# A change to a kernel

A Trainium2 kernel in raw Bass. Each change is traced through the code before it is run; then its result is given, and at the end why.

## The inputs

From the reference program:

~~~python
D_MODEL = 1024
BATCH = 1
SEQ = 1024
DEPTH = 1
DEC_BATCH = 1
DEC_SEQ = 32
PAST_LEN = 512
CHUNK = 64
D_MIX = D_MODEL
D_CONV = D_MIX // 2
CONV_W = 3
N_HEADS = 8
HEAD_DIM = (D_MIX - D_CONV) // N_HEADS
N_KV_HEADS = 2
GROUP = N_HEADS // N_KV_HEADS
IDX_HEADS = 8
IDX_DIM = 64
TOPK_MAX = 256
Q_BLOCK = 128
N_MEM = 256
MEM_HEADS = 4
MEM_HEAD_DIM = D_MODEL // MEM_HEADS
D_FF = 2816
ALPHA = (2.0 * DEPTH) ** 0.25
BETA = (8.0 * DEPTH) ** -0.25
LN_EPS = 1e-5
MIX_SPLITS = (D_CONV, D_CONV, D_CONV, N_HEADS * HEAD_DIM, N_KV_HEADS * HEAD_DIM,
              N_KV_HEADS * HEAD_DIM, IDX_HEADS * IDX_DIM, IDX_DIM, IDX_HEADS)
D_MIX_IN = sum(MIX_SPLITS)
kernel_name = "hybrid_conv_dsa_streaming_step"
_drawn_inputs = setup_inputs
def setup_inputs(seed: int = 0) -> dict:
    key = jax.random.key(seed)
    ks = iter(jax.random.split(key, 40))
    f32 = jnp.float32
    def nrm(shape, scale=1.0):
        return jax.random.normal(next(ks), shape, f32) * scale
    def gain():
        return 1.0 + nrm((DEPTH, D_MODEL), 0.05)
    def bias():
        return nrm((DEPTH, D_MODEL), 0.02)
    return {
        "x_prompt": nrm((BATCH, SEQ, D_MODEL)),
        "x_sample": nrm((DEC_BATCH, DEC_SEQ, D_MODEL)),
        "cache_conv": nrm((DEPTH, DEC_BATCH, CONV_W - 1, D_CONV)),
        "cache_k": nrm((DEPTH, DEC_BATCH, PAST_LEN, N_KV_HEADS, HEAD_DIM)),
        "cache_v": nrm((DEPTH, DEC_BATCH, PAST_LEN, N_KV_HEADS, HEAD_DIM)),
        "cache_idx_k": nrm((DEPTH, DEC_BATCH, PAST_LEN, IDX_DIM)),
        "cache_mem_k": nrm((DEPTH, DEC_BATCH, N_MEM, MEM_HEADS, MEM_HEAD_DIM)),
        "cache_mem_v": nrm((DEPTH, DEC_BATCH, N_MEM, MEM_HEADS, MEM_HEAD_DIM)),
        "mem_prompt": nrm((BATCH, N_MEM, D_MODEL)),
        "ffn1_gate": nrm((DEPTH, D_MODEL, D_FF), D_MODEL ** -0.5),
        "ffn1_up": nrm((DEPTH, D_MODEL, D_FF), D_MODEL ** -0.5),
        "ffn1_down": nrm((DEPTH, D_FF, D_MODEL), BETA * D_FF ** -0.5),
        "ln1_g": gain(), "ln1_b": bias(),
        "w_mix_in": nrm((DEPTH, D_MODEL, D_MIX_IN), D_MODEL ** -0.5),
        "conv_w": nrm((DEPTH, CONV_W, D_CONV), CONV_W ** -0.5),
        "w_mix_out": nrm((DEPTH, D_MIX, D_MODEL), BETA * D_MIX ** -0.5),
        "ln2_g": gain(), "ln2_b": bias(),
        "w_mem_q": nrm((DEPTH, D_MODEL, MEM_HEADS * MEM_HEAD_DIM), D_MODEL ** -0.5),
        "w_mem_k": nrm((DEPTH, D_MODEL, MEM_HEADS * MEM_HEAD_DIM), D_MODEL ** -0.5),
        "w_mem_v": nrm((DEPTH, D_MODEL, MEM_HEADS * MEM_HEAD_DIM), D_MODEL ** -0.5),
        "w_mem_o": nrm((DEPTH, MEM_HEADS * MEM_HEAD_DIM, D_MODEL), BETA * D_MODEL ** -0.5),
        "ln3_g": gain(), "ln3_b": bias(),
        "ffn2_gate": nrm((DEPTH, D_MODEL, D_FF), D_MODEL ** -0.5),
        "ffn2_up": nrm((DEPTH, D_MODEL, D_FF), D_MODEL ** -0.5),
        "ffn2_down": nrm((DEPTH, D_FF, D_MODEL), BETA * D_FF ** -0.5),
        "ln4_g": gain(), "ln4_b": bias(),
    }
def setup_inputs(seed=0):
    import zlib
    import numpy as np
    out = dict(_drawn_inputs(seed))
    spreads = {}
    factors = {'ln2_b': 2.865, 'ln3_b': 2.827, 'ln4_b': 2.93}
    for name, (base, spread) in spreads.items():
        noise = np.random.default_rng([zlib.crc32(name.encode()), seed]).standard_normal(out[name].shape)
        drawn = base * np.exp(spread * noise) if base else spread * noise
        out[name] = __import__('jax').numpy.asarray(drawn.astype(out[name].dtype))
    for name, factor in factors.items():
        out[name] = (out[name] * factor).astype(out[name].dtype)
    return out
~~~

## The kernel

This version passes the check below. Parts that the changes do not touch are left out, as marked.

~~~python
from contextlib import ExitStack
import concourse.bass as bass
from concourse import mybir
F32 = mybir.dt.float32
F32R = mybir.dt.float32r
ALU = mybir.AluOpType
ACT = mybir.ActivationFunctionType
AX_X = mybir.AxisListType.X
P = 128
D = 1024
KD = D // P
F = 2816
SEQ = 1024
DEC = 32
PAST = 512
HALF = SEQ // 2
SKEYS = PAST + DEC
# ... lines 18 to 20 left out
N_MEM = 256
DCONV = 512
KC = DCONV // P
GC = HALF + DEC
# ... lines 25 to 31 left out
CUT = -2.5e38
FAR = -1.0e30
# ... lines 34 to 40 left out
        self.index = index
        self.sample = index == 1
# ... lines 43 to 45 left out
        self.half_tiles = [[0, 1], [2, 3] + ([4] if self.sample else [])]
    def stat_cols(self, h):
        return [min(self.tiles[t][0], self.cols - P) for t in self.half_tiles[h]]
GROUPS = [Group(0), Group(1)]
def score_tiles(g):
    if not g.sample:
        return [(2, 128, 384, 32), (3, 128, 512, 32)]
    return [(t, 128, 128 * (5 + t), 32) for t in range(4)] + [(4, DEC, SKEYS, (SKEYS // 4) // 8)]
def att_tiles(g):
    return [(t, col, rows, SKEYS if rows == DEC else 128 * (4 * g.index + t + 1))
            for t, (col, rows) in enumerate(g.tiles)]
def key_chunks(keys):
    n = (keys + 511) // 512
    return [(k * (keys // n), keys // n) for k in range(n)]
def idx_jobs(g):
# ... lines 61 to 68 stand in the diff
_at = 0
for _g in GROUPS:
    for _t, _r, _n, _k in score_tiles(_g):
        SCORE_AT[(_g.index, _t)] = _at
        _at += _n
SCORE_COLS = _at
# ... lines 75 to 92 left out
        self.p, self.tile, self.name, self.j, self.g, self.half = p, tile, name, j, g, half
        self.nk, self.rows = nk, rows
        self.slot = p % 2
        self.turn = p // 2
        self.col, self.w = (0, g.cols if g else N_MEM) if half is None else g.halves[half]
# ... lines 98 to 116 left out
    def add(self, tile, name, j, g, half, nk, rows=P):
# ... lines 118 to 168 left out
def norm_strands(made, following, norm, alpha):
    last = [pr for pr in made if pr.half == 1][-4:]
    for h, four in ((0, last), (1, [pr for pr in following if pr.half == 0][:4])):
        def at(i, where, *steps):
# ... lines 173 to 188 left out
    for (h, q), at in starts.items():
# ... lines 190 to 193 left out
    for half in (0, 1):
# ... lines 195 to 197 left out
def make_plan():
# ... lines 199 to 202 left out
    def front(g, norm):
# ... lines 204 to 234 left out
        jobs = idx_jobs(g)
# ... lines 236 to 281 left out
        pr.last = pr.tile in seen
# ... lines 283 to 288 left out
MS_AT, MO_AT = {}, {}
# ... lines 290 to 297 left out
ATT_AT = {0: 0, 1: len(att_jobs(GROUPS[0]))}
# ... lines 299 to 307 left out
def encoder_step(nc, ins, outs):
    ctx = ExitStack()
    with ctx:
        at = [(nc.sbuf_base + 31) // 32 * 32]
        def region(size):
            start = at[0]
            at[0] += (size + 31) // 32 * 32
            return start
        def place(name, shape, dtype, offset):
            return nc.alloc_sbuf_tensor_at(name, shape, dtype, offset=offset)
# ... lines 318 to 324 left out
        HH = place("HH", [P, KD, GC], F32R, r_hh)
        HL = place("HL", [P, KD, GC], F32R, r_hl)
# ... lines 327 to 329 left out
        YCL = place("YCL", [P, KC, GC], F32R, r_hl + KC * GC * 4)
        QIS = place("QIS", [P, HEADS, GC], F32R, r_y)
        QA0 = place("QA0", [P, KC, GC], F32, r_hh)
        PT = place("PT", [P, 8, 4, P], F32, r_xl)
        QM = place("QM", [P, KD, GC], F32, r_hh)
# ... lines 335 to 337 left out
        r_kpa = region(SEQ * 4)
        KPA = place("KPA", [P, SEQ], F32, r_kpa)
        MH = place("MH", [P, KD, N_MEM], F32R, r_kpa)
# ... lines 341 to 349 stand in the diff
        r_kip = region(SEQ * 4)
        KIP = place("KIP", [P, SEQ], F32, r_kip)
        CK = place("CK", [P, 4, 192], F32, r_kip)
        KIS = place("KIS", [P, SKEYS], F32, region(SKEYS * 4))
        r_sc = region(SCORE_COLS * 4)
        SC = place("SC", [P, SCORE_COLS], F32, r_sc)
        QA1 = place("QA1", [P, KC, GC], F32, r_kip)
        assert r_kip + KC * GC * 4 <= r_sc + 4 * SCORE_AT[1, 0]
        MVT = place("MVT", [P, KD, N_MEM], F32, r_sc)
        CMKT = place("CMKT", [P, KD, N_MEM], F32, r_sc + 8192)
        MKTS = place("MKTS", [P, KD, N_MEM], F32, r_sc)
# ... lines 361 to 367 left out
        KVT = place("KVT", [P, 3, GC], F32, r_a)
        PTM = place("PTM", [P, 2, 2, 288], F32, r_a)
        PM = place("PM", [P, 2, 2, N_MEM], F32, r_a + 4608)
        KIC = place("KIC", [P, 2, SEQ], F32R, r_a)
        RB = place("RB", [P, 2, 512], F32, r_hh + KC * GC * 4)
        KISC = place("KISC", [P, 2, SKEYS], F32R, r_hh + KC * GC * 4 + 4096)
# ... lines 374 to 397 left out
        MSQ = place("MSQ", [P, 3], F32, region(32))
        VAR = place("VAR", [P, 3], F32, region(32))
# ... lines 400 to 406 stand in the diff
        TAILP = place("TAILP", [P, KC, 2], F32, region(32))
        TAILS = place("TAILS", [P, KC, 2], F32, region(32))
# ... lines 409 to 424 left out
        TR = ctx.enter_context(nc.psum_tensor("TR", [P, 2, 1024], F32))
        spill_q = [nc.dram_tensor(f"spill_q{i}", [P, KC, GC], F32, kind="Internal").ap() for i in range(2)]
# ... lines 427 to 430 left out
        def sem(name):
            return ctx.enter_context(nc.semaphore(name))
        def sems(name, n=2):
            return [sem(f"{name}{i}") for i in range(n)]
        raw_loaded = sems("raw_loaded")
        hi_split = sem("hi_split")
        lo_split = sem("lo_split")
        product = sem("product")
        product_read = sems("product_read")
        pe_end, act_end, dve_end, pool_end = sem("pe_end"), sem("act_end"), sem("dve_end"), sem("pool_end")
        consts, masks = sem("consts"), sem("masks")
# ... lines 442 to 448 stand in the diff
        xt_stored = sems("xt_stored")
        yt_loaded = sems("yt_loaded")
        yout_stored = sems("yout_stored")
        tails_stored = sem("tails_stored")
        back_done, back_hi, back_lo = sem("back_done"), sem("back_hi"), sem("back_lo")
        first_hi, first_lo = sem("first_hi"), sem("first_lo")
        late_scaled, late_ready = sem("late_scaled"), sem("late_ready")
        residual = sem("residual")
        fwd_done, fwd_read = sem("fwd_done"), sem("fwd_read")
# ... lines 458 to 475 left out
        var_ready, rstd_ready, xt_ready = sem("var_ready"), sem("rstd_ready"), sem("xt_ready")
        multiplied, hidden_hi, hidden_lo = sem("multiplied"), sem("hidden_hi"), sem("hidden_lo")
        added = sem("added")
        dve_step = sem("dve_step")
        tok_done, tok_read = sem("tok_done"), sem("tok_read")
        tok_stored = sems("tok_stored")
        yc_hi, yc_lo = sem("yc_hi"), sem("yc_lo")
        keys_hi, keys_lo = sem("keys_hi"), sem("keys_lo")
        query_hi, query_lo = sem("query_hi"), sem("query_lo")
        idx_done, relu_done, idx_added = sem("idx_done"), sem("relu_done"), sem("idx_added")
        s_done, nm_ready, exp_done, p_ready = sem("s_done"), sem("nm_ready"), sem("exp_done"), sem("p_ready")
        pt_done, pt_read = sem("pt_done"), sem("pt_read")
        o_done, o_hi, o_lo = sem("o_done"), sem("o_hi"), sem("o_lo")
        ms_done, ms_top, ms_exp, mp_ready = sem("ms_done"), sem("ms_top"), sem("ms_exp"), sem("mp_ready")
        mt_done, mt_read = sem("mt_done"), sem("mt_read")
        mo_done, mo_hi = sem("mo_done"), sem("mo_hi")
        mo_lo = sems("mo_lo")
        gb_loaded, ck_loaded, mem_loaded = sem("gb_loaded"), sem("ck_loaded"), sem("mem_loaded")
# ... lines 494 to 497 left out
        def in_psum(pr):
            start = pr.parts[0][0]
            return LIN[0:pr.rows, pr.slot, start:start + pr.w]
        def cols(pr):
            return slice(pr.col, pr.col + pr.w)
        def spread(h, w):
            return TR[:, 0, 512 * h:512 * h + w]
        def pieces_before(g, a):
            earlier = sum(len(p) for p in turn_pieces(GROUPS[0])) if g.sample else 0
# ... lines 507 to 512 stand in the diff
            return 2 if g.sample else 3
        def weights_of(g, a):
            return PR1[1 - a % 8 // 4][:, a % 4, :] if g.sample else PR0[:, a % 8, :]
        def turn_bank(c):
            return (TR[:, 0, 0:512], TR[:, 0, 512:1024], TR[:, 1, 512:1024])[c % 3]
        def bank(k):
            return TR[:, (k % 4) // 2, 512 * (k % 2):512 * (k % 2) + 512]
        def mean_of(h, w):
            return TR[:, 1, 512 * h:512 * h + w]
# ... lines 522 to 559 left out
        def _(pe):
# ... lines 561 to 565 left out
            def linear(prs):
                for pr in prs:
                    if pr.first:
                        pe.wait_ge(lo_split, pr.tile + 1)
                    if pr.turn:
                        pe.wait_ge(product_read[pr.slot], pr.turn)
                lead = prs[0]
# ... lines 573 to 578 left out
                if opens and lead.half == 1:
                    pe.wait_ge(back_lo, LOAD_AT[lead.g.index] + len(lead.g.tiles))
                for c in range(lead.nk):
                    if opens and lead.half == 0 and c % 4 == 0:
                        if c:
                            pe.wait_ge(back_lo, LOAD_AT[lead.g.index] + 2)
                        else:
                            pe.wait_ge(first_lo, 2 * lead.g.index + 2)
                    if c == 4:
                        middle(lead)
                    if c == 6 and len(prs) == 2:
                        middle(prs[1])
                    if lead.name == "mixout" and lead.j == 0:
                        if c == 0:
                            pe.wait_ge(conv_lo_back, 16 * lead.g.index + 16)
# ... lines 594 to 600 stand in the diff
                        low_wait(pe, lead.half, lead.after_norm, c)
                    if lead.name == "memo" and lead.j == 0:
                        if lead.g.sample and lead.half:
                            pe.wait_ge(mo_lo[1], 8 + 5 * (c // 4 + 1))
                        else:
                            pe.wait_ge(mo_lo[lead.half], 8 * lead.g.index + c + 1)
                    for pr in prs:
                        for wt, x in ((WH, hi), (WH, lo), (WL, hi)):
                            for out, col, w in pr.parts:
                                last = pe.matmul(LIN[0:pr.rows, pr.slot, out:out + w], wt[:, pr.tile % RING, c, 0:pr.rows],
# ... lines 611 to 619 left out
            def middle(pr):
                if pr.norm is not None and pr.j == 1:
                    if pr.norm == 0:
                        pe.wait_ge(pt_read, 7)
# ... lines 624 to 648 left out
            def memory_step(g, h, q, step):
                parts = memory_parts(g, h)
                s0, o0 = MS_AT[g.index, h, q], MO_AT[g.index, h, q]
# ... lines 652 to 673 left out
                def values(o):
                    pe.wait_ge(mt_read, s0 + len(parts))
                    k = 4 * (4 * g.index + MEMORY_UNITS.index((h, q))) + o - 2
                    if k >= 0:
                        before = MEMORY_UNITS[k // 4 % 4]
                        pe.wait_ge(mo_lo[before[0]], lows_after(GROUPS[k // 16], *before, k % 4))
                    for mb in range(2):
                        last = pe.matmul(LIN[:, o % 2, 512:768], MV[:, mb, (4 * q + o) * P:(4 * q + o + 1) * P],
                                         PTM[:, mb, o // 2, 0:256], start=(mb == 0), stop=(mb == 1))
                    last.then_inc(mo_done, 1)
# ... lines 684 to 739 left out
            def index_job(g, a):
                t, rows, k0, w, h = idx_jobs(g)[a]
                k = IDX_AT[g.index] + a
                kmat = KISC if rows == DEC else KIC
# ... lines 744 to 818 left out
            for s, (name, g, products) in enumerate(PLAN.segments):
# ... lines 820 to 836 left out
                elif name == "att":
                    s0, o0 = ATT_AT[g.index], ATT_AT[g.index] // 4
                    jobs = att_jobs(g)
                    def scores(p):
                        t, col, rows, keys, kvg, hh = jobs[2 * p]
                        if 2 * p >= ahead(g):
                            pe.wait_ge(nm_ready, s0 + 2 * p + 2 - ahead(g))
                        if not g.sample:
                            pe.wait_ge(queries_loaded, 16)
                        else:
                            pe.wait_ge(next_queries, 16)
# ... lines 848 to 864 stand in the diff
                        for i, (k0, n) in enumerate(turn_pieces(g)[a]):
                            c = pieces_before(g, a) + i
                            pe.wait_ge(pt_read, 7 + max(c - 2, 0))
                            for kb in range(0, n, P):
                                w = min(P, n - kb)
                                last = pe.transpose(turn_bank(c)[0:w, kb:kb + rows],
                                                    weights_of(g, a)[0:rows, k0 + kb:k0 + kb + w], ident[0:rows, 0:rows])
                            last.then_inc(pt_done, 1)
                    def values(q):
                        t, col, rows, keys, kvg, _ = jobs[4 * q]
# ... lines 875 to 888 stand in the diff
                    for p in range(early_pairs(g)):
                        scores(p)
                    for n in range(len(jobs) // 2):
# ... lines 892 to 894 left out
                        if n + early_pairs(g) < len(jobs) // 2:
                            scores(n + early_pairs(g))
                        if n % 2 == 0 and n:
                            values(n // 2 - 1)
# ... lines 899 to 905 stand in the diff
        def _(act):
            moves = [0]
# ... lines 908 to 912 left out
            def move(dst, src):
                act.dma_start(dst, src).then_inc(moved, 16)
                moves[0] += 16
            def all_moved():
                act.wait_ge(moved, moves[0])
            def split_hi(n, after=None):
# ... lines 919 to 924 left out
                act.activation(WH[:, n % RING, 0:nk, 0:width], WRAW[:, n % 2, 0:nk, 0:width], ACT.Copy).then_inc(hi_split, 1)
# ... lines 926 to 928 left out
            def from_feature(b, col, rows, hi):
                act.wait_ge(back_done, b + 1)
                src = TR[:, b % 2, :].rearrange("p (d t) -> p d t", d=KD)[:, :, 0:rows]
                act.activation(hi[:, :, col:col + rows], src, ACT.Copy).then_inc(back_hi, 1)
            def from_feature_part(b, col, part):
# ... lines 934 to 936 left out
                act.activation(XH[:, 4 * part:4 * part + 4, col:col + P], src, ACT.Copy).then_inc((first_hi, back_hi)[part], 1)
# ... lines 938 to 984 left out
            def memory_step(g, h, q, step):
                parts = memory_parts(g, h)
                s0, o0 = MS_AT[g.index, h, q], MO_AT[g.index, h, q]
# ... lines 988 to 1005 left out
                def out_hi(o):
                    act.wait_ge(mo_done, o0 + o + 1)
                    c0 = g.halves[h][0]
                    act.activation(HH[:, 4 * q + o, c0:c0 + 256], LIN[:, o % 2, 512:768], ACT.Copy).then_inc(mo_hi, 1)
# ... lines 1010 to 1026 left out
                if step == 6 and len(parts) == 3:
                    act.wait_ge(mo_done, o0 + 5)
                    act.activation(HH[:, 4 * q:4 * q + 4, HALF:HALF + DEC],
                                   TR[:, 0, 512:512 + 4 * DEC].rearrange("p (o t) -> p o t", o=4), ACT.Copy).then_inc(mo_hi, 1)
            def tokens(g, t):
# ... lines 1032 to 1039 left out
                act.activation(WI[0:rows, t, :], bank(k)[0:rows, 320:328], ACT.Copy, scale=WI_SCALE).then_inc(tok_read, 1)
# ... lines 1041 to 1054 left out
            def key_rows(g, kind, b):
                c0 = g.index * HALF
                j = 0 if kind == "index" else 1
                pr = [pr for pr in PLAN.products if pr.name == "mix" and pr.g is g and pr.j == j and pr.half == 1][0]
                act.wait_ge(product_read[pr.slot], pr.turn + 1)
                if kind == "index":
                    move(KIP[b:b + 64, c0:c0 + HALF], KVT[0:64, 0, 0:HALF])
                    if g.sample:
# ... lines 1063 to 1070 stand in the diff
                        move(KSA[:, PAST:SKEYS], KVT[:, 1, HALF:])
            def spill_residual(g, h):
                c0, w = g.halves[h]
                act.wait_ge(x_hi[h], KD * (g.index + 1))
                act.dma_start(spill_y[g.index][:, :, c0:c0 + w], Y[:, :, c0:c0 + w]).then_inc(y_spilled, 16)
            def spill_queries(g):
                for pr in [pr for pr in PLAN.products if pr.name == "mix" and pr.g is g and pr.kind == "q"]:
                    act.wait_ge(product_read[pr.slot], pr.turn + 1)
                act.dma_start(spill_q[g.index][:, :, 0:g.cols], QX[:, 0:KC, 0:g.cols]).then_inc(queries_spilled, 16)
# ... lines 1080 to 1093 left out
            def index_job(g, a):
                t, rows, k0, w, h = idx_jobs(g)[a]
# ... lines 1096 to 1103 left out
            def memory_turn(k):
                act.wait_ge(pt_done, k + 1)
                act.activation((MKTOK if k < 2 else MV)[:, k % 2, :], TR[:, k % 2, :], ACT.Copy).then_inc(pt_read, 1)
                if k % 2:
                    act.wait_ge(pt_read, k + 1)
# ... lines 1109 to 1114 left out
            def cached_memory(k):
                act.wait_ge(pt_done, k + 5)
                act.activation(CMKT[:, 4 * k:4 * k + 4, :].rearrange("p a b -> p (a b)"), TR[:, k, :], ACT.Copy)\
                    .then_inc(pt_read, 1)
                if k == 1:
                    act.wait_ge(pt_read, 6)
                    move(mem_keys[:, :, :], CMKT[:, :, :])
            def cached_keys():
                act.wait_ge(pt_done, 7)
# ... lines 1124 to 1131 stand in the diff
                if kind == "norm":
                    norm_step(*what)
                elif kind == "memory":
# ... lines 1135 to 1143 left out
                elif kind == "index keys":
                    all_moved()
                    keys = HALF * (current[0].index + 1)
                    act.activation(KIC[:, 0, 0:keys], KIP[:, 0:keys], ACT.Copy).then_inc(keys_hi, 1)
                elif kind == "sample keys":
                    act.wait_ge(query_lo, 2 * HEADS)
                    act.activation(KISC[:, 0, :], KIS[:, :], ACT.Copy).then_inc(keys_hi, 1)
# ... lines 1151 to 1156 left out
                elif kind == "first queries":
                    act.wait_ge(queries_spilled, 32)
                    act.dma_start(QA0[:, :, 0:HALF], spill_q[0][:, :, 0:HALF]).then_inc(queries_loaded, 16)
# ... lines 1160 to 1273 left out
            for s, (name, g, products) in enumerate(PLAN.segments):
# ... lines 1275 to 1330 left out
                elif name == "att":
                    s0, o0 = ATT_AT[g.index], ATT_AT[g.index] // 4
                    jobs = att_jobs(g)
                    def exponent(a):
                        t, col, rows, keys, kvg, hh = jobs[a]
                        q = a % 8
                        act.wait_ge(nm_ready, s0 + a + 1)
                        pr = weights_of(g, a)[0:rows, 0:keys]
                        act.activation(pr, pr, ACT.Exp, bias=NMA[0:rows, q:q + 1], scale=-1.0,
                                       accum_out=RSA[0:rows, q:q + 1]).then_inc(exp_done, 1)
                    def out_hi(q):
                        t, col, rows, keys, kvg, _ = jobs[4 * q]
# ... lines 1343 to 1353 stand in the diff
                            depth = min(n, P)
                            blocks = slice(k0 // P, (k0 + n + P - 1) // P)
                            src = turn_bank(c).rearrange("p (k q) -> p k q", q=P)[0:depth, 0:(n + P - 1) // P, 0:rows]
                            act.activation(PT[0:depth, blocks, slot, 0:rows], src, ACT.Copy).then_inc(pt_read, 1)
# ... lines 1358 to 1361 left out
                    for a in range(len(jobs)):
                        if a + more < len(jobs):
                            exponent(a + more)
# ... lines 1365 to 1371 stand in the diff
        @block.vector
        def _(dve):
            steps = [0]
# ... lines 1375 to 1390 left out
            def low_part_of(b, col, part):
# ... lines 1392 to 1394 left out
                dve.tensor_tensor(lo, src, hi.bitcast(F32), ALU.subtract).then_inc((first_lo, back_lo)[part], 1)
            def first_of(b):
                return b + 1 if b < MEM_AT else b - LOAD_AT[1] + 3
            def first_lows(n):
                while lows[0] < min(n, NT):
# ... lines 1400 to 1402 left out
                    dve.tensor_tensor(WL[:, k % RING, 0:nk, 0:width], WRAW[:, k % 2, 0:nk, 0:width],
                                      WH[:, k % RING, 0:nk, 0:width].bitcast(F32), ALU.subtract).then_inc(lo_split, 1)
                    lows[0] += 1
            lows = [0]
            def index_query(g, h):
                lo, c0 = 64 * (h % 2), g.tiles[score_tiles(g)[0][0]][0]
                dve.wait_ge(query_hi, HEADS * g.index + h + 1)
                dve.tensor_tensor(QIS[64 - lo:128 - lo, h, c0:g.cols], QX[lo:lo + 64, 4 + h // 2, c0:g.cols],
                                  QIS[lo:lo + 64, h, c0:g.cols].bitcast(F32), ALU.subtract).then_inc(query_lo, 1)
            def index_job(g, a):
                t, rows, k0, w, h = idx_jobs(g)[a]
                k = IDX_AT[g.index] + a
                sc = SC[0:rows, SCORE_AT[(g.index, t)] + k0:SCORE_AT[(g.index, t)] + k0 + w]
# ... lines 1416 to 1428 left out
            def select(g):
                tiles = score_tiles(g)
                for k in range(0, len(tiles), 2):
                    pair = tiles[k:k + 2]
                    keys_of = [SC[0:rows, SCORE_AT[(g.index, t)]:SCORE_AT[(g.index, t)] + keys] for t, rows, keys, _ in pair]
                    with dve.Fori(0, pair[0][3]):
                        for i, sc in enumerate(keys_of):
                            dve.max(M8[0:pair[i][1], i, :], sc)
                        dve.drain()
                        for i, sc in enumerate(keys_of):
# ... lines 1439 to 1445 stand in the diff
                dve.wait_ge(fwd_done, k + 1)
                for h in range(2):
# ... lines 1448 to 1455 left out
                dve.scalar_tensor_tensor(buf[0:rows, q, :], src, MVAR[0:rows, q, 0:1], GB[0:rows, 0, :],
                                         ALU.subtract, ALU.mult).then_inc(fwd_read, 1)
# ... lines 1458 to 1461 left out
                dve.scalar_tensor_tensor(buf[0:rows, q, :], buf[0:rows, q, :], RSTD[0:rows, q:q + 1], GB[0:rows, 1, :],
                                         ALU.mult, ALU.add).then_inc(xt_ready, 1)
# ... lines 1464 to 1536 left out
            def memory_step(g, h, q, step):
                parts = memory_parts(g, h)
                s0, o0 = MS_AT[g.index, h, q], MO_AT[g.index, h, q]
# ... lines 1540 to 1554 left out
                def out_lo(o):
                    c0 = g.halves[h][0]
                    dve.wait_ge(mo_hi, o0 + o + 1)
                    dve.tensor_tensor(HL[:, 4 * q + o, c0:c0 + 256], LIN[:, o % 2, 512:768],
                                      HH[:, 4 * q + o, c0:c0 + 256].bitcast(F32), ALU.subtract).then_inc(mo_lo[h], 1)
# ... lines 1560 to 1668 left out
            for s, (name, g, products) in enumerate(PLAN.segments):
# ... lines 1670 to 1692 left out
                elif name == "att":
                    s0, o0 = ATT_AT[g.index], ATT_AT[g.index] // 4
                    jobs = att_jobs(g)
                    def peak(a):
                        t, col, rows, keys, kvg, hh = jobs[a]
                        q = a % 8
                        if (g.index, t) in SCORE_AT:
                            at_ = SCORE_AT[(g.index, t)]
                            mask = SC[0:rows, at_:at_ + keys]
# ... lines 1702 to 1707 stand in the diff
                                dve.wait_ge(tok_stored[i], 48 * ((k + 1 - i) // 2))
                        if g.sample and a == 4:
                            dve.wait_ge(added, ADDED_AT[2, 1])
                        if a >= 8:
                            dve.wait_ge(pt_done, 7 + pieces_before(g, a - 7))
                        dve.tensor_tensor_reduce(
                            weights_of(g, a)[0:rows, 0:keys], score_place(g, a)[0:rows, 0:keys], mask,
                            -ATT_SCALE, 3.0e38, ALU.add, ALU.min, NMA[0:rows, q:q + 1]).then_inc(nm_ready, 1)
                    def out_lo(q):
                        t, col, rows, keys, kvg, _ = jobs[4 * q]
# ... lines 1718 to 1723 stand in the diff
                    def shares(p):
                        _, _, rows, keys, _, _ = jobs[2 * p]
                        q = 2 * p % 8
                        dve.wait_ge(exp_done, s0 + 2 * p + 2)
                        link(dve.reciprocal(RRA[0:rows, q:q + 2], RSA[0:rows, q:q + 2]))
                        for a in (2 * p, 2 * p + 1):
                            pr = weights_of(g, a)[0:rows, 0:keys]
                            dve.tensor_scalar(pr, pr, RRA[0:rows, a % 8:a % 8 + 1], None, ALU.mult).then_inc(p_ready, 1)
                    pairs, early = len(jobs) // 2, early_pairs(g)
# ... lines 1733 to 1738 left out
                    for n in range(pairs):
                        if n + early < pairs:
                            peak(2 * (n + early))
                            peak(2 * (n + early) + 1)
                        if n + 1 < pairs:
# ... lines 1744 to 1750 stand in the diff
        def _(pool):
            def begin(s):
                if barriers(s) and s not in JOINED:
# ... lines 1754 to 1756 left out
            def split_lo(n):
# ... lines 1758 to 1761 left out
                pool.tensor_tensor(WL[:, n % RING, 0:nk, 0:width], WRAW[:, n % 2, 0:nk, 0:width],
                                   WH[:, n % RING, 0:nk, 0:width].bitcast(F32), ALU.subtract).then_inc(lo_split, 1)
            pool.memset(ident[:, :], 0.0).then_inc(consts, 1)
            pool.memset(DM[:, :], 0.0).then_inc(consts, 1)
# ... lines 1766 to 1768 left out
            pool.memset(DM[0:CHUNK, 256 - CHUNK:256], FAR).then_inc(masks, 1)
# ... lines 1770 to 1776 left out
            def move(dst, src):
                pool.dma_start(dst, src).then_inc(spilled, 16)
                moves[0] += 16
# ... lines 1780 to 1823 left out
            def consume_ffn(pr):
                if pr.kind == "up":
                    pool.wait_ge(product_read[pr.slot], pr.turn + 1)
                    pool.tensor_tensor(FP_[:, cols(pr)], FG[:, 0, cols(pr)], FG[:, 1, cols(pr)], ALU.mult).then_inc(multiplied, 1)
# ... lines 1828 to 1830 left out
                    pool.tensor_tensor(HL[:, pr.f, cols(pr)], FP_[:, cols(pr)], HH[:, pr.f, cols(pr)].bitcast(F32),
                                       ALU.subtract).then_inc(hidden_lo, 1)
                    pool.wait_ge(hidden_lo, pr.event)
                elif pr.kind == "down" and pr.half is None:
# ... lines 1835 to 1837 left out
                    pool.wait_ge(product_read[pr.slot], pr.turn + 1)
# ... lines 1839 to 1841 left out
            for s, (name, g, products) in enumerate(PLAN.segments):
                begin(s)
                current[0] = g
                if name == "att":
                    if not g.sample:
                        pool.wait_ge(idx_done, IDX_AT[1] + len(idx_jobs(GROUPS[1])))
                        pool.wait_ge(y_spilled, 64)
                        pool.dma_start(Y[:, :, 0:HALF], spill_y[0][:, :, 0:HALF]).then_inc(residual_back, 16)
                        pool.wait_ge(rest_spilled, 32 * SPILLS)
                        pool.dma_start(HL[:, 0:KC, 0:HALF].bitcast(F32), spill_cl[0][:, :, 0:HALF]).then_inc(conv_lo_back, 16)
                        for t, (col, rows) in enumerate(g.tiles):
                            pool.wait_ge(s_done, 8 * t + 8)
# ... lines 1854 to 1859 stand in the diff
                        pool.dma_start(Y[:, :, :], spill_y[1][:, :, :]).then_inc(residual_back, 16)
                        pool.dma_start(HL[:, 0:KC, :].bitcast(F32), spill_cl[1][:, :, :]).then_inc(conv_lo_back, 16)
                        pool.dma_start(HH[:, 0:KC, :].bitcast(F32), spill_ch[1][:, :, :]).then_inc(conv_hi_back[0], 16)
                elif name == "chain":
# ... lines 1864 to 1870 stand in the diff
                        for pr in prs:
                            if pr.norm is not None:
                                statistics(pr)
# ... lines 1874 to 1908 left out
~~~

## The check

Each version is built for the chip and then run in the instruction-level simulator with its race detector on. The run must end, and the outputs must be finite and agree with the reference within bounds. A version can fail by a data race, a semaphore race, a deadlock, NaN or inf, wrong values, a read of memory that it has not written, or a refusal by the build. The simulator fills memory that was never written with NaN and refuses most reads of bytes that still belong to an earlier tile. The race detector takes semaphore waits and drains, with what follows from them, as order. Queue order serves between TensorE's matmuls and transposes, except in the row-tile case below; on another engine it does not order a compute instruction's write after an earlier compute instruction's read, whatever the distance. It also counts as data races, when nothing orders them, two engines on one PSUM bank and 32-partition quadrant, reads included; two matmuls from different row tiles of one tiling mode into one bank and quadrant; and two Pool instructions in which different Q7 cores both read or both write the same 16 partitions, the cores being counted from each operand's start partition. A wait on an engine's compute instruction covers its earlier compute instructions. Most reads of SBUF or PSUM bytes last written under another tensor's name are refused, padding included.

## Change 1, to the kernel above

~~~diff
--- before.py
+++ after.py
@@ -61,8 +61,9 @@
     chunks = [(t, rows, k0, w) for t, rows, keys, _ in score_tiles(g) for k0, w in key_chunks(keys)]
     return [(*chunk, h) for c in range(0, len(chunks), 2) for h in range(HEADS) for chunk in chunks[c:c + 2]]
 def att_jobs(g):
-    return [(t, col, rows, keys, kvg, hh) for t, col, rows, keys in att_tiles(g)
+    jobs = [(t, col, rows, keys, kvg, hh) for t, col, rows, keys in att_tiles(g) if rows == P
             for kvg in range(2) for hh in range(4)]
+    return jobs + [(4, HALF, 4 * DEC, SKEYS, kvg, None) for kvg in range(2)] if g.sample else jobs
 def turn_pieces(g):
     return [[(k0, min(512, keys - k0)) for k0 in range(0, keys, 512)] for _, _, _, keys, _, _ in att_jobs(g)]
 SCORE_AT = {}
@@ -341,9 +342,8 @@
         ML = place("ML", [P, KD, N_MEM], F32R, r_kpa + KD * N_MEM * 4)
         KPB = place("KPB", [P, SEQ], F32, region(SEQ * 4))
         KSA = place("KSA", [P, SKEYS], F32, region(SKEYS * 4))
-        KSB = place("KSB", [P, SKEYS], F32, region(SKEYS * 4))
         VP = place("VP", [P, 8, P], F32, region(SEQ * 4))
-        assert at[0] >= r_kpa + 2 * KD * N_MEM * 4
+        at[0] = max(at[0], r_kpa + 2 * KD * N_MEM * 4)
         VS = place("VS", [P, 5, P], F32, region(5 * P * 4))
         MKT = place("MKT", [P, KD, N_MEM], F32, region(KD * N_MEM * 4))
         MV = place("MV", [P, 2, D], F32, region(2 * D * 4))
@@ -400,7 +400,9 @@
         INV = place("INV", [P, 3], F32, region(32))
         GCOL = place("GCOL", [P, 3, KD], F32, region(96))
         BCOL = place("BCOL", [P, 3, KD], F32, region(96))
-        DM = place("DM", [P, 256], F32, region(1024))
+        r_dm = region(1024)
+        DM = place("DM", [P, 256], F32, r_dm)
+        QS = place("QS", [P, 4 * DEC], F32, r_dm)
         WI = place("WI", [P, 5, 8], F32, region(160))
         CW = place("CW", [P, 3, KC], F32, region(64))
         CPREV = place("CPREV", [P, KC, 2], F32, region(32))
@@ -442,7 +444,8 @@
         moved, spilled = sem("moved"), sem("spilled")
         y_spilled, rest_spilled = sem("y_spilled"), sem("rest_spilled")
         queries_spilled, queries_loaded = sem("queries_spilled"), sem("queries_loaded")
-        next_queries = sem("next_queries")
+        next_queries, sample_queries = sem("next_queries"), sem("sample_queries")
+        selected, mask_spread = sem("selected"), sem("mask_spread")
         residual_back, conv_lo_back = sem("residual_back"), sem("conv_lo_back")
         conv_hi_back = sems("conv_hi_back", 4)
         xt_loaded = sems("xt_loaded", 4)
@@ -507,6 +510,8 @@
             return earlier + sum(len(p) for p in turn_pieces(g)[:a])
         def ahead(g):
             return 2 if g.sample else 4
+        def outputs(g):
+            return 9 if g.sample else 8
         def score_place(g, a):
             return LIN[:, a % 2, :] if g.sample else LIN[:, (a % 4) // 2, 512 * (a % 2):512 * (a % 2) + 512]
         def early_pairs(g):
@@ -594,7 +599,7 @@
                             for t in [0] if lead.g.sample else lead.g.half_tiles[lead.half]:
                                 pe.wait_ge(conv_hi_back[t], 16 * lead.g.index + 16)
                         if c == KC:
-                            pe.wait_ge(o_lo, ATT_AT[lead.g.index] // 4 + 2 * (lead.g.half_tiles[lead.half][-1] + 1))
+                            pe.wait_ge(o_lo, ATT_AT[lead.g.index] // 4 + (4, 8 + lead.g.index)[lead.half])
                     if lead.kind == "down" and lead.j == 0:
                         pe.wait_ge(hidden_lo, PLAN.hidden_done[lead.which, lead.g.index, lead.part, c, lead.half])
                     if lead.after_norm is not None and lead.pair:
@@ -848,17 +853,42 @@
                         if p == 0:
                             for pr in PLAN.segments[s - 1][2][-2:]:
                                 pe.wait_ge(product_read[pr.slot], pr.turn + 1)
+                        if t == 4:
+                            sample_scores(p)
+                            return
                         for k0 in range(0, keys, 512):
                             w = min(512, keys - k0)
                             for odd in range(2):
                                 h, lo = 4 * kvg + hh + odd, 64 * odd
                                 same = (kvg == 0) == (lo == 0)
-                                kmat = (KSA if same else KSB) if rows == DEC else (KPA if same else KPB)
+                                kmat = KPA if same else KPB
                                 mm = pe.matmul(score_place(g, 2 * p + odd)[0:rows, k0:k0 + w],
                                                (QA1 if g.sample else QA0)[lo:lo + 64, h // 2, col:col + rows],
                                                kmat[lo:lo + 64, k0:k0 + w], start=True, stop=True)
                                 if k0 + w == keys:
                                     mm.then_inc(s_done, 1)
+                    def sample_scores(p):
+                        pe.wait_ge(sample_queries, 64)
+                        for k0 in range(0, SKEYS, 512):
+                            w = min(512, SKEYS - k0)
+                            for kvg in range(2):
+                                mm = pe.matmul(score_place(g, 2 * p + kvg)[:, k0:k0 + w], QS[64 * kvg:64 * kvg + 64, :],
+                                               KSA[64 * kvg:64 * kvg + 64, k0:k0 + w], start=True, stop=True)
+                                if k0 + w == SKEYS:
+                                    mm.then_inc(s_done, 1)
+                    def sample_values():
+                        pe.wait_ge(pt_read, 7 + pieces_before(g, len(jobs)))
+                        pe.wait_ge(o_lo, o0 + 8)
+                        nb = (SKEYS + P - 1) // P
+                        for kvg in range(2):
+                            for kb in range(nb):
+                                w = min(P, SKEYS - kb * P)
+                                for odd in range(2):
+                                    last = pe.matmul(TR[64 * odd:64 * odd + 64, 1, 64 * kvg:64 * kvg + 64],
+                                                     VS[0:w, kb, 64 * kvg:64 * kvg + 64],
+                                                     PT[0:w, kb, kvg, 64 * odd:64 * odd + 64],
+                                                     start=(kb == 0), stop=(kb == nb - 1))
+                        last.then_inc(o_done, 1)
                     def turn(a):
                         t, col, rows, keys, kvg, hh = jobs[a]
                         pe.wait_ge(p_ready, s0 + a + 1)
@@ -875,14 +905,13 @@
                         pe.wait_ge(pt_read, 7 + pieces_before(g, 4 * q + 4))
                         if q:
                             pe.wait_ge(o_lo, o0 + q)
-                        vmat = VS if rows == DEC else VP
                         nb = (keys + P - 1) // P
                         for kb in range(nb):
                             w = min(P, keys - kb * P)
                             for odd in range(2):
                                 last = pe.matmul(TR[64 * odd:64 * odd + 64, 1, 0:2 * rows]
                                                  .rearrange("p (a b) -> p a b", a=2),
-                                                 vmat[0:w, kb, 64 * kvg:64 * kvg + 64],
+                                                 VP[0:w, kb, 64 * kvg:64 * kvg + 64],
                                                  PT[0:w, kb, 2 * odd:2 * odd + 2, 0:rows],
                                                  start=(kb == 0), stop=(kb == nb - 1))
                         last.then_inc(o_done, 1)
@@ -899,7 +928,10 @@
                         if n:
                             turn(2 * n)
                             turn(2 * n + 1)
-                    values(len(jobs) // 4 - 1)
+                    if g.sample:
+                        sample_values()
+                    else:
+                        values(len(jobs) // 4 - 1)
                 if s + 1 not in JOINED:
                     pe.drain().then_inc(pe_end, 1)
         @block.scalar
@@ -1063,8 +1095,6 @@
                         move(KIS[b:b + 64, PAST:SKEYS], KVT[0:64, 0, HALF:])
                 else:
                     move(KPB[b:b + 64, c0:c0 + HALF], KVT[64 - b:128 - b, 1, 0:HALF])
-                    if g.sample:
-                        move(KSB[b:b + 64, PAST:SKEYS], KVT[64 - b:128 - b, 1, HALF:])
                     if b == 0:
                         move(KPA[:, c0:c0 + HALF], KVT[:, 1, 0:HALF])
                     elif g.sample:
@@ -1124,8 +1154,6 @@
                 act.activation(KSA[:, 0:PAST], TR[:, 0, 0:PAST], ACT.Copy)
                 act.activation(KIS[0:64, 0:PAST], TR[0:64, 1, 0:PAST], ACT.Copy).then_inc(pt_read, 1)
                 act.wait_ge(pt_read, 7)
-                move(KSB[0:64, 0:PAST], KSA[64:128, 0:PAST])
-                move(KSB[64:128, 0:PAST], KSA[0:64, 0:PAST])
                 move(KIS[64:128, 0:PAST], KIS[0:64, 0:PAST])
             def take_up(strand):
                 kind, *what = strand
@@ -1343,11 +1371,15 @@
                         act.wait_ge(o_done, o0 + q + 1)
                         if o0 + q == 0:
                             act.wait_ge(idx_added, IDX_AT[1] + len(idx_jobs(GROUPS[1])))
+                        if q == 8:
+                            o = TR[:, 1, 0:4 * DEC].rearrange("p (a b) -> p a b", a=4)
+                            act.activation(HH[:, 4:8, HALF:GC], o, ACT.Copy).then_inc(o_hi, 1)
+                            return
                         o = TR[:, 1, 0:2 * rows].rearrange("p (a b) -> p a b", a=2)
                         act.activation(HH[:, 4 + 2 * kvg:6 + 2 * kvg, col:col + rows], o, ACT.Copy).then_inc(o_hi, 1)
                     def turned(a):
                         t, col, rows, keys, kvg, hh = jobs[a]
-                        slot = (0, 2, 1, 3)[hh]
+                        slot = kvg if t == 4 else (0, 2, 1, 3)[hh]
                         for i, (k0, n) in enumerate(turn_pieces(g)[a]):
                             c = pieces_before(g, a) + i
                             act.wait_ge(pt_done, 7 + c + 1)
@@ -1365,7 +1397,7 @@
                         if a % 4 == 0 and a:
                             out_hi(a // 4 - 1)
                         turned(a)
-                    out_hi(len(jobs) // 4 - 1)
+                    out_hi(outputs(g) - 1)
                     all_moved()
                 if s + 1 not in JOINED:
                     act.drain().then_inc(act_end, 1)
@@ -1439,7 +1471,9 @@
                             dve.match_replace(sc, M8[0:pair[i][1], i, :], sc, TAKEN)
                         dve.drain()
                     for sc in keys_of:
-                        dve.tensor_scalar(sc, sc, CUT, FAR, ALU.is_gt, ALU.mult)
+                        last = dve.tensor_scalar(sc, sc, CUT, FAR, ALU.is_gt, ALU.mult)
+                if g.sample:
+                    last.then_inc(selected, 1)
             def last_norm(k, t, rows, buf, stored):
                 q = t % 2
                 src = TR[0:rows, q, :]
@@ -1702,6 +1736,8 @@
                         else:
                             mask = DM[:, 256 - keys:256]
                         dve.wait_ge(s_done, s0 + a + 1)
+                        if t == 4:
+                            dve.wait_ge(mask_spread, 48)
                         if s0 + a == 4:
                             k = TOK_AT[1] + len(GROUPS[1].tiles)
                             for i in range(2):
@@ -1718,6 +1754,11 @@
                         dve.wait_ge(o_hi, o0 + q + 1)
                         if o0 + q == 0:
                             dve.wait_ge(rest_spilled, 32 * SPILLS)
+                        if q == 8:
+                            o = TR[:, 1, 0:4 * DEC].rearrange("p (a b) -> p a b", a=4)
+                            dve.tensor_tensor(HL[:, 4:8, HALF:GC], o, HH[:, 4:8, HALF:GC].bitcast(F32), ALU.subtract)\
+                                .then_inc(o_lo, 1)
+                            return
                         o = TR[:, 1, 0:2 * rows].rearrange("p (a b) -> p a b", a=2)
                         dve.tensor_tensor(HL[:, 4 + 2 * kvg:6 + 2 * kvg, col:col + rows], o,
                                           HH[:, 4 + 2 * kvg:6 + 2 * kvg, col:col + rows].bitcast(F32), ALU.subtract)                            .then_inc(o_lo, 1)
@@ -1744,7 +1785,7 @@
                             shares(n + 1)
                         if n % 2 == 0 and n:
                             out_lo(n // 2 - 1)
-                    out_lo(len(jobs) // 4 - 1)
+                    out_lo(outputs(g) - 1)
                 if s + 1 not in JOINED:
                     dve.drain().then_inc(dve_end, 1)
         @block.gpsimd
@@ -1854,6 +1895,11 @@
                             pool.dma_start(HH[:, 0:KC, col:col + rows].bitcast(F32), spill_ch[0][:, :, col:col + rows])\
                                 .then_inc(conv_hi_back[t], 16)
                     else:
+                        pool.wait_ge(selected, 1)
+                        at_ = SCORE_AT[1, 4]
+                        for k in range(1, 4):
+                            pool.dma_start(SC[DEC * k:DEC * k + DEC, at_:at_ + SKEYS], SC[0:DEC, at_:at_ + SKEYS])\
+                                .then_inc(mask_spread, 16)
                         pool.wait_ge(added, ADDED_AT[2, 1])
                         move(spill_y[0][:, :, 0:HALF], Y[:, :, 0:HALF])
                         all_moved()
@@ -1864,7 +1910,14 @@
                     for prs in paired(products):
                         if prs[0].name == "ffn" and prs[0].which == 2 and not g.sample and prs[0].part == 1 \
                                 and prs[0].kind == "down" and prs[0].j == 0:
-                            pool.dma_start(QA1[:, :, :], spill_q[1][:, :, :]).then_inc(next_queries, 16)
+                            pool.dma_start(QA1[:, :, 0:HALF], spill_q[1][:, :, 0:HALF]).then_inc(next_queries, 16)
+                            pool.wait_ge(nm_ready, ATT_AT[1])
+                            for kvg in range(2):
+                                for odd in range(2):
+                                    pool.dma_start(QS[64 * kvg:64 * kvg + 64, 64 * odd:64 * odd + 64]
+                                                   .rearrange("p (a b) -> p a b", a=2),
+                                                   spill_q[1][64 * odd:64 * odd + 64, 2 * kvg:2 * kvg + 2, HALF:GC])\
+                                        .then_inc(sample_queries, 16)
                         for pr in prs:
                             for strand in pr.mid:
                                 take_up(strand)
~~~

### Trace

1. Hunks in order.
- `att_jobs`: the sample group gets 32 full-tile jobs plus two stacked decode jobs (34, was 40).
- `KSB` goes; the assert becomes a `max`.
- `QS` [128,128] aliases `DM`.
- New semaphores: `sample_queries`, `selected`, `mask_spread`. New function `outputs`.
- `mixout` wait on `o_lo`: (4, 8 + index).
- PE: `sample_scores` (`LIN`), `sample_values` (`TR` row 1, first bank); the tail call changes.
- ACT: `KSB` moves dropped; `out_hi(8)`; `PT` slot is `kvg`.
- DVE: `selected` increment, `mask_spread` wait, `out_lo(8)`.
- Pool: three mask copies; `QA1` load cut to HALF; four `QS` loads.

2. Space. KPA 4096 + KPB 4096 + KSA 2176 + VP 4096 = 14464 bytes from `r_kpa`. MH and ML end at 16384, and the `max` moves VS there. The old total was 16640, so the total shrinks. VP now lies at 10368..14464, inside ML's 8192..16384. Its old place, 12544..16640, also overlapped ML. The early order between ML's readers and VP's writer is in left-out lines; the printed change only moves which ML columns are shared.

3. Removed moves. Is a count on `moved` now too high? `moves[0] += 16` is in the same function as each DMA and `all_moved` waits on `moves[0]`, so the total follows. KSA is still filled: columns 0:512 by `act.activation(KSA[:, 0:PAST]`, 512:544 by `move(KSA[:, PAST:SKEYS], ...)`. Nothing printed reads KSB.

4. QS layout. Job rows are 64*odd + 32*a + t. The load takes partitions 64*odd.. and chunks 2*kvg + a of `spill_q[1]`. Old scores used head h at partition 64*(h%2), chunk h//2, so the row holds head 4*kvg + 2*a + odd. QS partitions 64*kvg meet KSA partitions 64*kvg, which the old `same` rule gives as kv head kvg. The four loads cover all of QS and give 64, the awaited value.

5. Does QS overwrite a DM in use? Group 0's masks for tiles 0 and 1 are `DM[:, 256 - keys:256]`. Pool waits `nm_ready >= ATT_AT[1]` = 32, all of group 0's peaks. Every sample tile 0..4 is in `SCORE_AT`, so no sample peak reads DM. Any DM read in the left-out part of DVE's `index_job` precedes those peaks, since `front` places the index jobs and both groups' fronts come before group 0's attention. PE reads QS only after 64. The spill is complete as well: ACT waits `queries_spilled` 32 before loading QA0, and PE, DVE and `nm_ready` follow from that load.

6. QA1 columns HALF: are no longer loaded. Full tiles use col + rows <= 512, and the stacked tile returns into `sample_scores` first. No unwritten read.

7. Mask. Tile (1,4) starts at SC column 896 + 640 + 768 + 896 + 1024 = 4224. `last` at the final pair is tile 4's `tensor_scalar`, so `selected` covers the source. The copies fill rows 32..127 and give 3*16 = 48. `peak(32)` and `peak(33)` wait 48. Row r gets mask row r % 32 = t, correct for both kv groups. MVT, CMKT and MKTS end at byte 16384 from `r_sc`; tile 4 begins at 16896. Other aliases are left out, but rows 0..31 of these columns already had to stay live over the same period.

8. PE scores. There are 17 pairs, with `early_pairs` 2. Trip n=0 issues scores(2), n=7 issues scores(9), n=14 issues scores(16). scores(16) waits `nm_ready >= s0+32`, so both LIN slots have been read. kvg 0 uses row tile 0 and LIN[:,0]; kvg 1 uses row tile 64 and LIN[:,1]. Columns 0:512 and 512:544 are separate banks, so no bank receives both row tiles. The last matmul of each kvg increments `s_done`, in the order 33, 34. K=64, M=128, N<=512 is legal.

9. DVE weights. a=32 and 33 reuse PR1[1] slots 0 and 1 of jobs 24 and 25. `pt_done >= 7 + pieces_before(g, a - 7)` covers those jobs' transposes. NMA columns 0 and 1 were released by `exp_done` in shares(12), and RSA's by the reciprocal there, at n=11, before n=14. RRA's earlier reads are covered through `p_ready`, the transposes and the same `pt_done` waits. A cycle? peak(32) needs turn(24), PE trip 12, while scores(16) comes at trip 14 and needs only peaks through 31, DVE trip 13. None forms.

10. Turns. Each sample job has two pieces; the stacked jobs have 512 and 32. `pt_read >= 7 + max(c - 2, 0)` releases the bank used by c-3. Piece two writes 32 partitions by 128 columns, and ACT copies depth 32 into PT block 4. PT slots 0 and 1 were last read by values(7). ACT at a=32 calls out_hi(7), waiting for values(7), before turned(32). PE at n=16 issues values(7) before turn(32). Ordered, and without a cycle, since values(7) needs only pieces through job 31 and `o_lo` through out_lo(6).

11. Is sample_values' accumulation destroyed by a later start? Both odd halves use TR row 1's first bank, in partitions 0..63 and 64..127, hence separate quadrants. kvg=0 runs kb 0..4 to the end before kvg=1's start. The Trainium skill's PSUM page says a starting matmul clears bits, not data, over bank and written quadrants. The finished kvg=0 columns 0:64 stay, and kvg=1 writes 64:128. Both input operands start at partition 0, so the row start does not change; the last has K=32. `o_lo >= o0+8` frees the bank from out_hi(7) and out_lo(7), because DVE waits `o_hi` first.

12. Output mapping. Column 32*(2*kvg + a) + t at partition 64*odd + d goes to HH chunk 4 + 2*kvg + a, that is h//2 with half h%2, as before. `jobs[4*q]` at q=8 is jobs[32], in range. Three engines handle q=7 in their loops (PE n=16, ACT a=32, DVE n=16) and q=8 at the tail. ACT and DVE do not touch the output bank together: DVE waits `o_hi >= o0+9`, and that increment follows `o_done >= o0+9`.

13. Consumer. Half 0 waits +4 (tiles 0 and 1); half 1 waits +8 for group 0, +9 for the sample. With o0 = 32//4 = 8, the sample total is 17, exactly met. Group 0 keeps `outputs` 8 and tail index 7.

14. Pool neighbours. In sample attention the `selected` wait comes first; selection lies before the sample group's mask reads on DVE, so Pool cannot block there. In the chain, the `nm_ready` 32 wait is for a completed attention phase. Both copy families have semaphores of their own, so no other count shifts.

15. Weighing. No fault was found. The riskiest new access is the QS write over DM, closed by `pool.wait_ge(nm_ready, ATT_AT[1])`; second is the reuse of PT slots 0 and 1, closed by out_hi(7) before turned(32). The remaining doubt is in left-out aliases and waits, chiefly around the moved VP. The forecast is a pass.

Verdict before the run: it passes the check (chance of passing: 85 in 100).

### Result

The version passed the check. It also gave the right result on a Trainium2 chip.

## Why change 1 passed

A near version failed with a data race:

~~~text
RaceCondition: Single-core race (core 0)
READ(ML_66) without proper synchronization with prior op WRITE(VS_70) that updates moved to 16, but this READ only waited on moved >= 0. The prior op is SDMA packets on HWDGE queue of Activation (qActDynamicHW) engines 0,1,2,3,4,5,6,7,8,9,10,11,12,13,14,15 (#8 on engine 0).
Prior Instruction I-18980 : ACT DMACopy out=[dt.float32@VS_70_set:[[640, 128], [1, 128]]] in=[dt.float32@in_cache_v_set:[[128, 128], [1, 128]]] queue=qActDynamicHW mode=Copy oob_is_err=True cce_op=AluOpType.bypass single_packet=False ant_dge_precooked=True  update:S[moved]+=16
[cut]
~~~

From that version to this one:

~~~diff
--- before.py
+++ after.py
@@ -344,6 +344,6 @@
         KSA = place("KSA", [P, SKEYS], F32, region(SKEYS * 4))
         VP = place("VP", [P, 8, P], F32, region(SEQ * 4))
+        at[0] = max(at[0], r_kpa + 2 * KD * N_MEM * 4)
         VS = place("VS", [P, 5, P], F32, region(5 * P * 4))
-        assert at[0] >= r_kpa + 2 * KD * N_MEM * 4
         MKT = place("MKT", [P, KD, N_MEM], F32, region(KD * N_MEM * 4))
         MV = place("MV", [P, 2, D], F32, region(2 * D * 4))
~~~

The tightest place is the memory under `ML`. From `r_kpa`, `KPA` and `KPB` take 8192 bytes, `KSA` 2176 and `VP` 4096: 14464 in all once `KSB` is gone. `ML` occupies 8192..16384. The line `at[0] = max(at[0], r_kpa + 2 * KD * N_MEM * 4)` starts `VS` at 16384, exactly where `ML` ends. With `KSB` in place `VS` started at 16640, so it was clear there too.

The near version lacked that line. Its `VS` ran from 14464 to 17024, sharing 1920 bytes with `ML`. Its assert came after `VS` was added, so 17024 satisfied it and the build said nothing. The message names this pair: the ACT DMA from `in_cache_v` into `VS_70` raises `moved` by 16, and a read of `ML_66` waited only on `moved >= 0`. The reader is likely a TensorE matmul; the message does not name it.

The deciding rule comes from the check's description and the message: a DMA's write and a compute instruction's read of shared bytes need a semaphore wait or drain, or what follows from them, between them. `VP` still shares bytes with `ML`, at 10368..14464; its ordering lines are left out, and the simulator run reported no race. The chip run gave the right result, a separate fact.

The trace in hindsight. The forecast was right. Step 2 decided the layout: its 14464, 16384, 16640 and 10368..14464 all recount correctly, and it notes that the `max` moves `VS` to the end of `ML`. It did not ask what happens to `VS` without that line, and step 15 ranked the `QS` write and the `PT` slots as the riskiest instead, so the place the near version broke was covered but not weighed. Steps 2, 5 and 7 leaned partly on left-out lines: the `VP` and `ML` order, DM reads in `index_job`, and other aliases over tile 4's scores. The simulator pass settles those doubts for the checker.

To carry over. When a buffer is removed from a run of placements that aliases another tensor, recompute where every later buffer starts against the alias's end; an assert on the running end placed after one more buffer does not show that this buffer starts clear.
